# Two-layer modulated transformer backbone with gMLP and grouped-query attention

A Trainium2 kernel in Tile, and a series of changes to it. Each change is traced through the code, then its result is given.

The kernel takes 512 latent and 256 context tokens through FFN, gMLP, FFN, FFN and attention, and the latent ones alone through a last FFN, keeping the residual in six `z` tiles of 128 tokens each. TensorE multiplies operands that are mostly cut, as in `split`, into a high and a low part, with three matmuls for most products, into PSUM banks of 512 fp32. Weights flow from DRAM through `raw` tiles into at most six `w` tiles, in the fixed order of `weight_order`; `wlive` and `reserve` count the slots. After each sublayer `End` normalizes the blocks and builds the transposed, modulated input of the next one or, after the last, writes the output, while filler generators do side work between matmuls. Tile derives the semaphores from tile accesses, and `issue_after` and `Pinned` add ordering.

## The inputs

The reference program's inputs, by name, type and shape:

~~~text
x: float32 [1, 512, 1024]
c: float32 [1, 1024]
ctx: float32 [1, 256, 1024]
c_ctx: float32 [1024]
w_mod: float32 [2, 1024, 9216]
b_mod: float32 [2, 9216]
ln_g: float32 [2, 3, 1024]
ln_b: float32 [2, 3, 1024]
ffn_w_in: float32 [2, 2, 1024, 5632]
ffn_w_out: float32 [2, 2, 2816, 1024]
gmlp_w_in: float32 [1, 1024, 6144]
gmlp_ln_g: float32 [1, 3072]
gmlp_ln_b: float32 [1, 3072]
gmlp_w_s: float32 [1, 8, 128, 128]
gmlp_b_s: float32 [1, 8, 128]
gmlp_w_out: float32 [1, 3072, 1024]
attn_w_qkv: float32 [1, 1024, 1536]
attn_q_norm: float32 [1, 128]
attn_k_norm: float32 [1, 128]
attn_w_o: float32 [1, 1024, 1024]
~~~

## The kernel

This version passes the check below. Parts that the changes do not touch are left out, as marked.

~~~python
from contextlib import ExitStack, contextmanager, nullcontext
import concourse.bass as bass
import concourse.tile as tile
from concourse import bass_isa, mybir
from concourse.masks import make_identity
F32 = mybir.dt.float32
F32R = mybir.dt.float32r
AF = mybir.ActivationFunctionType
ALU = mybir.AluOpType
AX = mybir.AxisListType
P = 128
D = 1024
KD = D // P
LAT = 512
CTX = 256
NB_LAT = LAT // P
NB_CTX = CTX // P
NB = NB_LAT + NB_CTX
TOK = LAT + CTX
DEPTH = 2
N_MOD = 9
D_FF = 2816
GMLP_HALF = 3072
GMLP_CH = GMLP_HALF // P
GMLP_GROUPS = 8
HEAD_DIM = 128
N_HEADS = 8
N_KV = 2
GRID_W = 64
ALPHA = (2.0 * DEPTH) ** 0.25
LN_EPS = 1e-5
RMS_EPS = 1e-6
FFN_CHUNKS = [4, 3, 3, 4, 4, 4]
GMLP_CHUNKS = [3, 3, 3, 3, 3, 3, 2, 4]
W_BUFS = 6
RAW_BUFS = 3
MRAW_BUFS = 3
FILL_DELAY = 0
FFN_FILLS = [(4, 4), (4, 5), (0, 6), (0, 0)]
MOD_PLAN = [
# ... lines 41 to 48 left out
    def __init__(self, tc, engine):
        self.tc, self.engine = tc, engine
# ... lines 51 to 55 left out
class Backbone:
    def __init__(self, tc, io):
        self.tc, self.nc, self.io = tc, tc.nc, io
        nc = tc.nc
        self.pe, self.dve, self.act = Pinned(tc, nc.tensor), nc.vector, nc.scalar
        self.sp = Pinned(tc, nc.sync)
    def run(self):
        tc = self.tc
        with (
            tc.tile_pool(name="const", bufs=1) as self.const,
            tc.tile_pool(name="main", bufs=1) as self.main,
            tc.tile_pool(name="small", bufs=2) as self.small,
            tc.tile_pool(name="psum", bufs=8, space=bass.MemoryType.PSUM) as self.psum,
            tc.tile_pool(name="dram", bufs=1, space=bass.MemoryType.DRAM) as self.dram,
        ):
            self.body()
    def bank(self):
        return self.psum.tile([P, 512], F32, tag="ps", name="ps")
    def t3(self, *shape):
        return self.main.tile([P, *shape], F32, tag="t3", bufs=5, name="t3")
    def mid(self, *shape):
        return self.main.tile([P, *shape], F32R, tag="mid", bufs=4, name="mid")
    def sm(self, shape, name, bufs=4, dt=F32):
        if shape == [P]:
            name, bufs = "s512", 6
        elif shape == [2, P]:
            name, bufs = "s1024", 2
        return self.small.tile([P, *shape], dt, tag=name, name=name, bufs=bufs)
    def mm(self, out, lhsT, rhs, start, stop):
        self.pe.matmul(out, lhsT, rhs, start=start, stop=stop)
    def tp(self, out, in_):
        n = in_.shape[0]
        self.pe.transpose(out, in_, self.ident[0:n, 0:n])
    def split(self, hi, lo, src):
        i = self.act.copy(hi, src)
        self.dve.tensor_tensor(lo, src, hi.bitcast(F32), ALU.subtract)
        return i.ins
# ... lines 93 to 101 left out
    def weight_order(self):
        io = self.io
        seq = []
        def ffn(l, s):
            wi = io["ffn_w_in"][l, s].rearrange("(k p) f -> p k f", p=P)
            wo = io["ffn_w_out"][l, s]
            f0 = 0
            for n in FFN_CHUNKS:
                for f in range(f0, f0 + n):
                    for o in (0, D_FF):
                        seq.append(wi[:, :, o + f * P : o + f * P + P])
                for f in range(f0, f0 + n):
                    seq.append(wo[f * P : f * P + P, :])
                f0 += n
        ffn(0, 0)
        wi = io["gmlp_w_in"][0].rearrange("(k p) f -> p k f", p=P)
        for cc in range(GMLP_HALF // 512):
            for q in range(4):
                o = GMLP_HALF + cc * 512
                seq.append(wi[:, 2 * q : 2 * q + 2, o : o + 512])
        seq.append(wi[:, :, 0:P])
        j0 = 0
        for n in GMLP_CHUNKS:
            for j in range(j0 + 1, min(j0 + n + 1, GMLP_CH)):
                seq.append(wi[:, :, j * P : j * P + P])
            for j in range(j0, j0 + n):
                seq.append(io["gmlp_w_out"][0][j * P : j * P + P, :])
            j0 += n
        ffn(0, 1)
        ffn(1, 0)
        wq = io["attn_w_qkv"][0].rearrange("(k p) f -> p k f", p=P)
        for o in (1024, 0, 512):
            for q in range(4):
                seq.append(wq[:, 2 * q : 2 * q + 2, o : o + 512])
        for h in range(N_HEADS):
            seq.append(io["attn_w_o"][0][h * P : h * P + P, :])
        ffn(1, 1)
        self.wseq, self.wraw, self.wready, self.wlive, self.reserve = seq, [], [], 0, 0
    def load_raw(self, most=RAW_BUFS):
        while len(self.wraw) < most and self.wseq:
            src = self.wseq.pop(0)
            raw = self.main.tile([P, 1024], F32, tag="raw", bufs=RAW_BUFS, name="raw")
            dst = raw if len(src.shape) == 2 else raw[:, :].rearrange("p (a b) -> p a b", b=src.shape[2])
            self.sp.dma_start(dst, src)
            self.wraw.append(raw)
    def pump(self, most=9):
        self.load_raw()
        while self.wlive + self.reserve < W_BUFS and self.wraw and most:
            raw = self.wraw.pop(0)
            w = self.main.tile([P, 2, 1024], F32R, tag="w", bufs=W_BUFS, name="w")
            for c in self.cuts:
                self.split(w[:, 0, c], w[:, 1, c], raw[:, c])
            self.wready.append(w)
            self.wlive += 1
            self.load_raw()
            most -= 1
    def weights(self, n):
        while len(self.wready) < n:
            assert self.wlive + self.reserve < W_BUFS
            self.pump(1)
        out, self.wready = self.wready[:n], self.wready[n:]
        return out
    def release(self, n):
        self.wlive -= n
    def mod_raw(self):
        while len(self.mraw) < MRAW_BUFS and self.mseq:
            l, i, half, k = self.mseq.pop(0)
            o = i * D + half * 512
            raw = self.main.tile([P, 512], F32, tag="mraw", bufs=MRAW_BUFS, name="mraw")
            self.sp.dma_start(raw, self.io["w_mod"][l, k * P : k * P + P, o : o + 512])
            self.mraw.append(raw)
    def mod_unit(self, l, i):
# ... lines 174 to 176 left out
        if i % 3 == 2:
            gate = self.main.tile([P, 2, D], F32, tag="gate", bufs=1, name="gate")
        for half in range(2):
# ... lines 180 to 182 left out
            accs = [self.main.tile([P, 512], F32, tag="acc", bufs=2, name="acc") for _ in range(nconds)]
# ... lines 184 to 212 left out
    def fill(self):
        todo, self.pending = self.pending, []
        with self.tc.high_priority(offset=-FILL_DELAY), self.behind():
            for f in todo:
                f()
            next(self.filler, None)
    def fill_affine(self, n):
        with self.behind():
            for _ in range(n):
                next(self.affine_filler, None)
    @contextmanager
    def behind(self):
        with ExitStack() as stack:
            for i in (self.last_rstd, self.last_low):
                if i is not None:
                    stack.enter_context(self.tc.issue_after(i))
            yield
    def need(self, *units):
        for u in units:
            while u not in self.mod_done:
                self.fill()
    def need_affine(self):
        for _ in self.affine_filler:
            pass
    def mod_vectors(self, l, i, nconds, prev):
        dve = self.dve
        A = self.sm([2, KD], "modA", 2)
        B = self.sm([2, KD], "modB", 2)
# ... lines 241 to 254 left out
    def new_h(self, ctx=True):
        m = self.main
        self.hl = [m.tile([P, KD, LAT], F32R, tag="hA", bufs=2, name="hA") for _ in range(2)]
        if ctx:
            self.hc = [m.tile([P, KD, CTX], F32R, tag="hB", bufs=2, name="hB") for _ in range(2)]
    def hblock(self, b):
        return (self.hl, b * P, 0) if b < NB_LAT else (self.hc, (b - NB_LAT) * P, 1)
    def h_transposes(self, b, half):
        ps = self.bank()
        for kk in range(4):
            k = half * 4 + kk
            self.tp(ps[:, kk * P : kk * P + P], self.z[b][:, k * P : k * P + P])
        return ps
    def h_modulate(self, *parts):
        out = []
        for b, half, ps, on_dve in parts:
            h, o, c = self.hblock(b)
            h32 = self.t3(512)
            for kk in range(4):
                k = half * 4 + kk
                s = slice(kk * P, kk * P + P)
                sc, bi = self.A[:, c, k : k + 1], self.B[:, c, k : k + 1]
                if on_dve:
                    self.dve.tensor_scalar(h32[:, s], ps[:, s], sc, bi, ALU.mult, ALU.add)
                else:
                    self.act.activation(h32[:, s], ps[:, s], AF.Identity, bias=bi, scale=sc)
            ks = slice(half * 4, half * 4 + 4)
            out.append((h[0][:, ks, o : o + P], h[1][:, ks, o : o + P], h32[:, :].rearrange("p (k t) -> p k t", t=P)))
        lows = []
        for hi, lo, src in out:
            self.act.copy(hi, src)
            lows.append(
                lambda hi=hi, lo=lo, src=src: self.dve.tensor_tensor(lo, src, hi.bitcast(F32), ALU.subtract)
            )
        return lows
    def make_h(self, b):
        banks = [self.h_transposes(b, half) for half in range(2)]
        for low in self.h_modulate((b, 0, banks[0], False), (b, 1, banks[1], True)):
            self.last_low = low().ins
    def norm_stats(self, st):
        mv = self.sm([2], "mv")
        self.dve.bn_aggr(mv, st)
        return mv, self.rstd(mv[:, 1:2], 1)
    def norm_bias(self, mv, rs):
        nb = self.sm([1], "nb")
        self.dve.scalar_tensor_tensor(nb, mv[:, 0:1], -1.0, rs, ALU.mult, ALU.mult)
        return nb
    def ln_row(self, name, l, j):
        t = self.main.tile([P, D], F32, tag="gb", bufs=1, name="ln_row")
        self.sp.dma_start(t, self.io[name][l, j].unsqueeze(0).to_broadcast([P, D]))
        return t
    def affine(self, l, j, blocks):
        for name, op in (("ln_g", ALU.mult), ("ln_b", ALU.add)):
            row = self.ln_row(name, l, j)
            yield
            for b in range(blocks):
                for half in range(2):
                    s = slice(half * 512, half * 512 + 512)
                    z = self.z[b][:, s]
                    self.dve.scalar_tensor_tensor(z, row[:, s], ALPHA, z, ALU.mult, op)
                yield
    def accumulate(self, b, acts, ws, factor, st=None):
        n = len(acts)
        c = 0 if b < NB_LAT else 1
        banks = [self.bank(), self.bank()]
        order = [(half, f) for half in range(2) for f in range(n)]
        if b == 0:
            if st is None:
                order.sort(key=lambda x: x[1] == n - 1)
            else:
                order.insert(n + 1, order.pop(n - 1))
        for half, f in order:
            s = slice(half * 512, half * 512 + 512)
            ahi, alo = acts[f](b)
            w, ps = ws[f], banks[half]
            self.mm(ps, ahi, w[:, 0, s], f == 0, False)
            self.mm(ps, ahi, w[:, 1, s], False, False)
            self.mm(ps, alo, w[:, 0, s], False, f == n - 1)
        def add(half):
            s = slice(half * 512, half * 512 + 512)
            tmp = self.t3(512)
            self.dve.scalar_tensor_tensor(tmp, banks[half], factor, self.gate[:, c, s], ALU.mult, ALU.mult)
            self.dve.tensor_tensor(self.z[b][:, s], self.z[b][:, s], tmp, ALU.add)
            if st is not None:
                self.dve.bn_stats(st[:, half], self.z[b][:, s])
        return add
    def out_proj(self, acts, factor, nblocks, end=None):
        ws = self.weights(len(acts))
        self.pump()
# ... lines 344 to 350 left out
        self.release(len(acts))
    def hook(self):
        if self.hooks:
            self.hooks.pop(0)()
    def in_proj(self, out, w, h, ks=range(KD), cols=slice(None)):
        for k in ks:
            s = slice(k * P, k * P + P)
            self.mm(out[:, cols], w[:, 0, s], h[0][:, k, cols], k == 0, False)
            self.mm(out[:, cols], w[:, 0, s], h[1][:, k, cols], False, False)
            self.mm(out[:, cols], w[:, 1, s], h[0][:, k, cols], False, k == KD - 1)
    def act_of(self, m):
        return lambda b: (m[:, 0, b * P : b * P + P], m[:, 1, b * P : b * P + P])
    def in_projs(self, ctx):
        wg, wu = self.weights(2)
        def run():
            pg, pu, pc = self.bank(), self.bank(), None
            self.in_proj(pg, wg, self.hl)
            self.in_proj(pu, wu, self.hl)
            if ctx:
                pc = self.bank()
                self.in_proj(pc[:, 0:CTX], wg, self.hc)
                self.in_proj(pc[:, CTX : 2 * CTX], wu, self.hc)
            return pg, pu, pc
        return run
    def opening_latent(self):
        ws = [self.weights(2) for _ in range(2)]
        banks = [[self.bank() for _ in range(2)] for _ in range(2)]
        early, late = slice(0, 2 * P), slice(2 * P, LAT)
        def part(n, cols):
            for ps, w in zip(banks[n], ws[n]):
                self.in_proj(ps, w, self.hl, cols=cols)
        def first():
            part(0, early)
            self.hook()
            part(1, early)
            part(0, late)
            self.pump()
            return *banks[0], None
        def second():
            part(1, late)
            return *banks[1], None
        return [first, second]
    def opening(self):
        ws = [self.weights(2) for _ in range(2)]
        banks = [[self.bank() for _ in range(3)] for _ in range(2)]
        def context(n):
            for x in range(2):
                self.in_proj(banks[n][2][:, x * CTX : x * CTX + CTX], ws[n][x], self.hc)
        def first():
            for x in range(2):
                self.in_proj(banks[0][x], ws[0][x], self.hl)
                self.hook()
            self.in_proj(banks[1][0], ws[1][0], self.hl)
            context(0)
            self.pump()
            return banks[0]
        def second():
            self.in_proj(banks[1][1], ws[1][1], self.hl)
            context(1)
            return banks[1]
        return [first, second]
    def ffn(self, l, i, nblocks, end):
        ctx = nblocks > NB_LAT
        n = nblocks * P
        for ci, size in enumerate(FFN_CHUNKS):
            last = ci == len(FFN_CHUNKS) - 1
            acts = []
            for f in range(size):
                closing = f == size - 1
                if not self.begun:
                    if f or ci:
                        self.pump()
                    opening = self.opening if ctx else self.opening_latent
                    self.begun = opening() if self.hooks else [self.in_projs(ctx)]
                pg, pu, pc = self.begun.pop(0)()
                s = self.t3(n)
                m = self.mid(2, n)
                def glu(cols, g, u):
                    self.act.activation(s[:, cols], g, AF.Silu)
                    self.dve.tensor_tensor(s[:, cols], s[:, cols], u, ALU.mult)
                    self.split(m[:, 0, cols], m[:, 1, cols], s[:, cols])
                if ci == 0:
                    fills, affines = FFN_FILLS[f]
# ... lines 434 to 442 left out
                self.fill_affine(affines)
                acts.append(self.act_of(m))
            if ci == 0:
                self.need((l, i + 2))
                self.need_affine()
            self.out_proj(acts, 0.5, nblocks, end if last else None)
    def token_proj(self, blocks, evacuate, reserve=0, fills=1, between=None):
        ws = self.weights(4)
        self.reserve = reserve
        banks = {b: self.bank() for b in blocks}
        def part(q, b):
            h, o, _ = self.hblock(b)
            for kk in range(2):
                k = 2 * q + kk
                s = slice(kk * 512, kk * 512 + 512)
                hh, hl = h[0][:, k, o : o + P], h[1][:, k, o : o + P]
                self.mm(banks[b], hh, ws[q][:, 0, s], k == 0, False)
                self.mm(banks[b], hh, ws[q][:, 1, s], False, False)
                self.mm(banks[b], hl, ws[q][:, 0, s], False, k == KD - 1)
        if self.hooks:
            groups = [blocks[:2], blocks[2:4], blocks[4:]]
        elif between is not None:
            groups = [blocks[:3], blocks[3:]]
            self.hooks = [between]
        else:
            groups = [blocks]
        for group in groups:
            for q in range(4):
                for b in group:
                    part(q, b)
                    if q == 3:
                        evacuate(b, banks[b])
                if group is groups[-1]:
                    self.release(1)
                    if q < 3:
                        self.pump()
                        for _ in range(fills):
                            self.fill()
                            self.fill_affine(1)
            self.hook()
        self.pump()
    def gmlp(self, l, i, nblocks, end):
        nc, io, dve, act = self.nc, self.io, self.dve, self.act
        CC = GMLP_HALF // 512
        spill = [self.dram.tile([TOK, 512], F32, name=f"v_spill{cc}") for cc in range(CC)]
        vst = [self.const.tile([P, CC, 6], F32, name=f"vst{b}") for b in range(NB)]
        def group(g):
            wg = self.sm([P], "w_s", 2)
            self.sp.dma_start(wg, io["gmlp_w_s"][0, g])
# ... lines 492 to 505 left out
        def fetch(j):
            if j < GMLP_CH:
                vr = self.t3(NB, P)
                src = spill[j // 4][:, (j % 4) * P : (j % 4) * P + P].rearrange("(b p) c -> p b c", p=P)
                self.sp.dma_start(vr, src)
                vraw.append(vr)
# ... lines 512 to 539 left out
        var = self.const.tile([P, NB], F32, name="v_var")
        mean = self.const.tile([P, NB], F32, name="v_mean")
# ... lines 542 to 547 left out
        nb = self.const.tile([P, NB], F32, name="v_nb")
        dve.scalar_tensor_tensor(nb, mean, -1.0, rs, ALU.mult, ALU.mult)
        def spatial(vn, wT):
            mix = []
            for bb in range(NB // 2):
                ps = self.bank()
                for h in range(2):
                    b = 2 * bb + h
                    o = ps[:, h * 2 * P : (h + 1) * 2 * P]
                    self.mm(o, vn[:, 0, b], wT, True, False)
                    self.mm(o, vn[:, 1, b], wT, False, True)
                mix.append(ps)
            return mix
        def project():
            (wu,) = self.weights(1)
            pu, pc = self.bank(), self.bank()
            self.in_proj(pu, wu, self.hl)
            self.in_proj(pc[:, 0:CTX], wu, self.hc)
            self.release(1)
            return pu, pc
        vns = [normed(3)]
        j0 = 0
        for n in GMLP_CHUNKS:
            acts = []
            for j in range(j0, j0 + n):
                g = j // 3
                if j % 3 == 0:
                    if j:
                        grp = grp_next
                    following = group(g + 1) if g + 1 < GMLP_GROUPS else iter((None, None, None))
                wT, r, bs = grp
                grp_next = next(following)
                vn = vns.pop(0)
                if not j:
                    us = [project(), project()]
                mix = spatial(vn, wT)
                if j and j + 1 < GMLP_CH:
                    us.append(project())
                pu, pc = us.pop(0)
                fetch(j + 2)
                closing = j == j0 + n - 1
                base = self.sm([P], "base", 2)
                dve.scalar_tensor_tensor(base, r, self.sguT[:, GMLP_CH + j : GMLP_CH + j + 1], bs, ALU.mult, ALU.add)
                gain = self.sguT[:, j : j + 1]
                S = self.t3(NB, P)
# ... lines 593 to 644 left out
    def attention(self, l, i, nblocks, end):
# ... lines 646 to 655 left out
        self.rope_t = self.main.tile([P, NB_LAT, 2, 64], F32, tag="gb", bufs=1, name="rope_t")
# ... lines 657 to 664 left out
        def q_proj(half, **kw):
            if half:
                self.wlive += 1
            tag, bufs = ("w", W_BUFS) if half else ("hB", 2)
            q = self.main.tile([P, NB_LAT, 4, P], F32, tag=tag, bufs=bufs, name="q_tok")
            q_tok.append(q)
            self.token_proj(
                range(NB_LAT),
                lambda b, ps: act.copy(q[:, b], ps[:, :].rearrange("p (h d) -> p h d", d=P)),
                1 + half,
                **kw,
            )
        def q_norm(half, b):
            q = q_tok[half][:, b]
            self.rms(q, 4, self.qk_gain[:, 0])
            self.rope(q, 4, b, nc.gpsimd if half else dve)
        def q_transposed(half, b):
            if half:
                dst = [qT1[:, x, :, b * P : b * P + P] for x in range(2)]
            else:
                o = slice((b % 2) * P, (b % 2) * P + P)
                dst = [qT0[:, :, b * P : b * P + P], qT0_lo[b // 2][:, :, o]]
            for h in range(4):
                qT_of[4 * half + h, b] = [d[:, h] for d in dst]
            self.transposed([q_tok[half][:, b, h] for h in range(4)], dst)()
        def k_transposed(x):
            for b0 in (0, 3):
                self.transposed(
                    [ks[b0 // 3][:, b, x * P : x * P + P] for b in range(3)],
                    [
                        kT[x][:, t, b0 * P : (b0 + 3) * P].rearrange("p (n t) -> p n t", t=P)
                        for t in range(2)
                    ],
                )()
# ... lines 699 to 705 left out
        def scores(n):
            h, b = units[n]
            qh, ql = qT_of[h, b]
            k = kT[h // 4]
            sc = [self.bank(), self.bank()]
            mx = self.sm([2], "mx")
            for half in range(2):
                c = slice(half * 384, half * 384 + 384)
                o = sc[half][:, 0:384]
                self.mm(o, qh, k[:, 0, c], True, False)
                self.mm(o, qh, k[:, 1, c], False, False)
                self.mm(o, ql, k[:, 0, c], False, True)
                dve.tensor_reduce(mx[:, half : half + 1], o, AX.X, ALU.max)
            nm = self.sm([1], "nm")
            dve.tensor_scalar(nm, mx[:, 0:1], mx[:, 1:2], -scale, ALU.max, ALU.mult)
            return sc, nm
        def softmax(sc, nm):
            p = self.t3(2, 384)
            su = self.sm([2], "su")
            for half in range(2):
                act.activation(
                    p[:, half], sc[half][:, 0:384], AF.Exp, bias=nm, scale=scale,
                    accum_out=su[:, half : half + 1],
                )
            ri = self.sm([1], "ri")
            dve.tensor_tensor(ri, su[:, 0:1], su[:, 1:2], ALU.add)
            dve.reciprocal(ri, ri)
            act.mul(p, p, ri)
            return p[:, :, :].rearrange("p a b -> p (a b)")
        GROUPS = ((0, 4), (4, NB))
# ... lines 736 to 745 left out
        def values(pr):
            h, b = units[2 * pr]
            v = vv[h // 4]
            po = self.bank()[:, 0 : 2 * P]
            for t0, t1 in ((0, 3), (3, NB)):
                for t in range(t0, t1):
                    g = GROUPS[t >= 4][0]
                    ph, pl = [pT[pr % 2][g][:, x, t - g] for x in range(2)]
                    self.mm(po, v[:, 0, t], ph, t == 0, False)
                    self.mm(po, v[:, 0, t], pl, False, False)
                    self.mm(po, v[:, 1, t], ph, False, t == NB - 1)
                if t1 < NB:
                    yield
            if b == 0 and (h % 2 == 0 or h == 7):
                new_o(h)
            c = slice(b * P, b * P + 2 * P)
            self.split(o_t[h][:, 0, c], o_t[h][:, 1, c], po)
            yield
        def new_o(h):
            if h < 4:
                self.wlive += 1
                self.reserve -= 1
                assert self.wlive <= W_BUFS
            tag, bufs = (("w", W_BUFS), ("hB", 2), ("z", NB))[max(0, h // 2 - 1)]
            n = 1 if tag == "z" else 2
            o = self.main.tile([P, 2, n, LAT], F32R, tag=tag, bufs=bufs, name="o_t")
            for x in range(n):
                o_t[h + x] = o[:, :, x]
        def outputs(kv):
            return [
                lambda b, o=o_t[4 * kv + h]: (o[:, 0, b * P : b * P + P], o[:, 1, b * P : b * P + P])
                for h in range(4)
            ]
        def first_scores():
            k_transposed(0)
            for b in range(2):
                q_transposed(0, b)
            for n in range(AHEAD):
                state[n] = softmax(*scores(n))
        AHEAD = 3
        state = {}
        q_proj(0)
        qT0 = self.main.tile([P, 4, LAT], F32R, tag="hB", bufs=2, name="qT0")
        qT0_lo = [self.main.tile([P, 4, 2 * P], F32R, tag="z", bufs=NB, name="qT0_lo") for _ in range(2)]
        for b in range(NB_LAT):
            q_norm(0, b)
        q_proj(1, between=first_scores)
        k_transposed(1)
        for b in (2, 3):
            q_transposed(0, b)
        self.need((l, i + 2))
        qT1 = self.main.tile([P, 2, 4, LAT], F32R, tag="hA", bufs=2, name="qT1")
        pA = self.main.tile([P, 4 * D], F32R, tag="hA", bufs=2, name="pT")
        pB = self.main.tile([P, 2, 4, 2 * P], F32R, tag="hB", bufs=2, name="pT")
        whole = pA[:, 0 : 3 * D].rearrange("p (x t c) -> p x t c", x=2, t=NB)
        rest = pA[:, 3 * D : 4 * D].rearrange("p (x t c) -> p x t c", x=2, t=2)
        pT = [{0: whole[:, :, 0:4], 4: whole[:, :, 4:NB]}, {0: pB, 4: rest}]
        out_at = {14: (0,), 16: (1,), 18: (2, 3)}
        queue = []
        self.cuts = [slice(0, 512), slice(512, D)]
        def step():
            if queue and next(queue[0], self) is self:
                queue.pop(0)
                step()
        for n in range(len(units)):
            if n < 12 and n % 3 == 1:
                q_norm(1, n // 3)
            if n + AHEAD < len(units):
                sc = scores(n + AHEAD)
                todo = probs(n, state.pop(n))
                for f in todo:
                    f()
# ... lines 818 to 828 left out
            for b in out_at.get(n, ()):
                if b == 0:
                    wo = self.weights(4)
                    acts = outputs(0)
                add = self.accumulate(b, acts, wo, 1.0)
                add(0)
                add(1)
                if b == NB_LAT - 1:
                    self.release(6)
            if n % 2:
                self.pump(1)
        wo = self.weights(4)
        self.cuts = [slice(0, D)]
        def closing(b, st):
            if b == 1:
                while queue:
                    step()
            return self.accumulate(b, outputs(1), wo, 1.0, st)
        end.run(NB_LAT, closing)
        self.release(4)
    def setup(self):
        nc, io, const = self.nc, self.io, self.const
        self.ident = const.tile([P, P], F32, name="ident")
        make_identity(nc, self.ident)
        one = const.tile([P, 1], F32, name="one")
        nc.gpsimd.memset(one, 1.0)
        self.mhalf = const.tile([P, 1], F32, name="mhalf")
        nc.gpsimd.memset(self.mhalf, -0.5)
        self.cs = const.tile([P, 2 * KD], F32, name="cs")
        self.modT = [const.tile([P, 2, N_MOD * KD], F32, name=f"modT{l}") for l in range(DEPTH)]
        self.lnT = const.tile([P, 2, DEPTH * 3 * KD], F32, name="lnT")
        self.sguT = const.tile([P, 2 * GMLP_CH], F32, name="sguT")
        self.qk_gain = const.tile([P, 2, P], F32, name="qk_gain")
        self.ones = const.tile([P, P], F32R, name="ones")
        rowsof = lambda ap: ap.rearrange("(k p) -> k p", p=P)
        def columns(dst, srcs, func=None):
            rows = self.sm([P], "rows", 2)
            n = 0
            for s in map(rowsof, srcs):
                self.sp.dma_start(rows[n : n + s.shape[0], :], s)
                n += s.shape[0]
            def finish():
                ps = self.bank()
                self.tp(ps[:, 0:n], rows[0:n, :])
                if func is None:
                    self.dve.tensor_copy(dst, ps[:, 0:n])
                else:
                    self.act.activation(dst, ps[:, 0:n], func)
            return finish
        self.bT = const.tile([P, 2 * KD], F32, name="bT")
        steps = [
            columns(self.cs, [io["c"][0], io["c_ctx"]], AF.Silu),
            columns(self.bT, [io["b_mod"][0, 0 : 2 * D]]),
        ]
        self.dve.tensor_copy(self.ones, one[:, :].to_broadcast([P, P]))
        for f in steps:
            f()
        self.csr = const.tile([P, KD, 4], F32R, name="csr")
        cs = self.cs[:, :].rearrange("p (c k) -> p k c", k=KD)
        self.last_split = self.split(self.csr[:, :, 0:2], self.csr[:, :, 2:4], cs)
        self.brow = const.tile([P, 512], F32, name="brow")
        nc.gpsimd.memset(self.brow, 0.0)
        self.z = [self.main.tile([P, D], F32, tag="z", bufs=NB, name="z") for _ in range(NB)]
        def rest():
            steps = [columns(self.lnT[:, t], [io[name].rearrange("l j d -> (l j d)")]) for t, name in enumerate(("ln_g", "ln_b"))]
            steps.append(columns(self.sguT, [io["gmlp_ln_g"][0], io["gmlp_ln_b"][0]]))
            for t, name in enumerate(("attn_q_norm", "attn_k_norm")):
                self.sp.dma_start(self.qk_gain[:, t], io[name].to_broadcast([P, P]))
            yield
            for f in steps:
                f()
                yield
            for b in range(NB):
                self.act.mul(self.z[b], self.z[b], ALPHA)
                yield
        self.affine_filler = rest()
    def start(self):
        io, act, dve = self.io, self.act, self.dve
        wm = io["w_mod"][0].rearrange("(k p) f -> p k f", p=P)
        Q = D // 4
        self.new_h()
        A = self.A = self.sm([2, KD], "modA", 2)
        B = self.B = self.modT[0][:, :, 0:KD]
        raws = []
        def load(q):
            for i in (1, 0):
                for kh in range(2):
                    raw = self.main.tile([P, 4, Q], F32, tag="mid", bufs=4, name="mod_raw")
                    o = i * D + q * Q
                    self.sp.dma_start(raw, wm[:, 4 * kh : 4 * kh + 4, o : o + Q])
                    raws.append(raw)
        def load_x(q):
            for b in range(NB_LAT):
                c = slice(q * Q, q * Q + Q)
                self.sp.dma_start(self.z[b][:, c], io["x"][0, b * P : b * P + P, c])
        def gemv(q):
            row = self.bank()
            for n in range(2):
                for kh in range(2):
                    w = self.main.tile([P, 2, 4, Q], F32R, tag="w", bufs=W_BUFS, name="mod_w")
                    self.split(w[:, 0], w[:, 1], raws.pop(0))
                    for kk in range(4):
                        k = 4 * kh + kk
                        o = row[0:4, n * Q : n * Q + Q]
                        self.mm(o, self.csr[:, k], w[:, 0, kk], k == 0, False)
                        self.mm(o, self.csr[:, k], w[:, 1, kk], False, k == KD - 1)
            rs = self.t3(512)
            act.copy(rs[0:4, :], row[0:4, :])
            return rs
        def vectors(q, rs):
            ps = self.bank()
            for x in range(4):
                self.tp(ps[:, 4 * x : 4 * x + 4], rs[0:4, x * P : x * P + P])
            ks = slice(2 * q, 2 * q + 2)
            for n, i in enumerate((1, 0)):
                js = slice(i * KD + 2 * q, i * KD + 2 * q + 2)
                m = self.modT[0][:, :, js]
                view = ps[:, 8 * n : 8 * n + 8].rearrange("p (k s c) -> p s c k", s=2, c=2)
                dve.tensor_tensor(m, view[:, 0], self.bT[:, js].unsqueeze(1).to_broadcast([P, 2, 2]), ALU.add)
                dve.tensor_tensor(m, view[:, 1], m, ALU.add)
                if i:
                    dve.tensor_scalar(A[:, :, ks], m, 1.0, None, ALU.add)
        def affine(on_act, dst, src, c, k):
            if on_act:
                act.activation(dst, src, AF.Identity, bias=B[:, c, k : k + 1], scale=A[:, c, k : k + 1])
            else:
                dve.tensor_scalar(dst, src, A[:, c, k : k + 1], B[:, c, k : k + 1], ALU.mult, ALU.add)
        def latent(q):
            banks = [self.bank(), self.bank()]
            for x, ps in enumerate(banks):
                for b in range(NB_LAT):
                    k = 2 * q + x
                    self.tp(ps[:, b * P : b * P + P], self.z[b][:, k * P : k * P + P])
            def finish():
                for x, ps in enumerate(banks):
                    k = 2 * q + x
                    h32 = self.t3(LAT)
                    affine(x == 0, h32, ps, 0, k)
                    self.split(self.hl[0][:, k], self.hl[1][:, k], h32)
            return finish
        def context(q):
            ps = self.bank()
            for x in range(2):
                for b in range(NB_CTX):
                    k = 2 * q + x
                    o = x * CTX + b * P
                    self.tp(ps[:, o : o + P], self.z[NB_LAT + b][:, k * P : k * P + P])
            h32 = self.t3(2, CTX)
            for x in range(2):
                affine(x == 0, h32[:, x], ps[:, x * CTX : x * CTX + CTX], 1, 2 * q + x)
            ks = slice(2 * q, 2 * q + 2)
            self.split(self.hc[0][:, ks], self.hc[1][:, ks], h32)
        tiles = []
        def project(n, q0, q1):
            if n == len(tiles):
                tiles.append((self.weights(2), [self.bank(), self.bank()]))
            for w, ps in zip(*tiles[n]):
                self.in_proj(ps, w, self.hl, range(2 * q0, 2 * q1))
        load(0)
        with self.tc.issue_after(self.last_split):
            rs = gemv(0)
        load_x(0)
        load(1)
        self.load_raw(2)
        load_x(1)
        finish = latent(0)
        vectors(0, rs)
        finish()
        for q in range(4):
            if q < 3:
                rs = gemv(q + 1)
                if q == 0:
                    self.load_raw(2)
                if q < 2:
                    load(q + 2)
                    load_x(q + 2)
                else:
                    for b in range(NB_CTX):
                        self.last_load = self.sp.dma_start(self.z[NB_LAT + b], io["ctx"][0, b * P : b * P + P]).ins
            project(0, q, q + 1)
            if q < 3:
                finish = latent(q + 1)
                vectors(q + 1, rs)
                finish()
            if q:
                project(1, 0 if q == 1 else q, q + 1)
            if q >= 2:
                context(2 * q - 4)
                context(2 * q - 3)
        def rest(ws, banks):
            pc = self.bank()
            for x in range(2):
                self.in_proj(pc[:, x * CTX : x * CTX + CTX], ws[x], self.hc)
            return *banks, pc
        self.begun = [lambda t=t: rest(*t) for t in tiles]
        self.sp = self.nc.sync
    def body(self):
        self.weight_order()
        self.mseq, self.mraw, self.pending, self.hooks = [], [], [], []
        self.mod_done = set()
        self.last_rstd = self.last_low = None
        self.cuts = [slice(0, D)]
        self.setup()
        self.start()
        plan = [
            (self.ffn, 0, 0, NB),
            (self.gmlp, 0, 3, NB),
            (self.ffn, 0, 6, NB),
            (self.ffn, 1, 0, NB),
            (self.attention, 1, 3, NB),
            (self.ffn, 1, 6, NB_LAT),
        ]
        for n, (f, l, i, nblocks) in enumerate(plan):
            self.set_fillers(n)
            end = End(self, l, i // 3, plan[n + 1] if n + 1 < len(plan) else None)
            with self.tc.issue_after(self.last_load) if n == 0 else nullcontext():
                f(l, i, nblocks, end)
class End:
    def __init__(self, k, l, j, nxt):
        self.k, self.l, self.j, self.nxt = k, l, j, nxt
    def begin(self):
# ... lines 1050 to 1060 left out
        k.new_h(blocks > NB_LAT)
    def run(self, nblocks, accumulate):
        self.begin()
        (self.last if self.nxt is None else self.inner)(nblocks, accumulate)
    def inner(self, nblocks, accumulate):
        k = self.k
        lows = []
        for b in range(nblocks):
# ... lines 1069 to 1076 left out
            if 0 < b <= NB_LAT:
# ... lines 1078 to 1083 left out
                else:
                    lows += k.h_modulate((b - 1, 0, banks[0], False))
                    nb = k.norm_bias(mv, rs)
                    lows.pop(0)()
                    lows += k.h_modulate((b - 1, 1, banks[1], False))
            else:
                nb = k.norm_bias(mv, rs)
            if not final:
                k.act.activation(k.z[b], k.z[b], AF.Identity, bias=nb, scale=rs)
        for f in lows:
            f()
        if nblocks == NB_LAT:
            k.hooks = [lambda: k.make_h(NB_LAT - 1)]
        if self.nxt[3] > NB_LAT:
            k.hooks = [lambda b=b: k.make_h(b) for b in range(NB_LAT, NB)]
        k.affine_filler = k.affine(self.l, self.j, NB if self.l == 0 else NB_LAT)
    def last(self, nblocks, accumulate):
        k = self.k
        late = None
        k.dve = Pinned(k.tc, k.nc.vector)
        for b in range(nblocks):
            st = k.sm([2, 6], "st")
            add = accumulate(b, st)
            add(0)
            add(1)
            mv, rs = k.norm_stats(st)
            if late:
                late()
            nb = k.norm_bias(mv, rs)
            def late(b=b, rs=rs, nb=nb):
                cut = 512 if b < nblocks - 1 else 640
                for eng, s in ((k.dve, slice(0, cut)), (k.nc.gpsimd, slice(cut, D))):
                    z = k.z[b][:, s]
                    if b == nblocks - 1 and eng is k.dve:
                        eng.tensor_scalar(z, z, rs, nb, ALU.mult, ALU.add)
                    else:
                        k.act.activation(z, z, AF.Identity, bias=nb, scale=rs)
                    eng.tensor_tensor(z, z, self.g[:, s], ALU.mult)
                    eng.tensor_tensor(z, z, self.b[:, s], ALU.add)
                    k.sp.dma_start(k.io["out"][0, b * P : b * P + P, s], z)
        late()
def backbone(tc, io):
    Backbone(tc, io).run()
_INS = [
    "x", "c", "ctx", "c_ctx", "w_mod", "b_mod", "ln_g", "ln_b", "ffn_w_in", "ffn_w_out",
    "gmlp_w_in", "gmlp_ln_g", "gmlp_ln_b", "gmlp_w_s", "gmlp_b_s", "gmlp_w_out",
    "attn_w_qkv", "attn_q_norm", "attn_k_norm", "attn_w_o",
]
def rope_table():
    import numpy as np
    quarter = HEAD_DIM // 4
    freqs = (10000.0 ** (-np.arange(quarter, dtype=np.float32) / np.float32(quarter))).astype(np.float32)
    t = np.arange(LAT)
# ... lines 1137 to 1139 left out
def kernel(**inputs):
# ... lines 1141 to 1145 left out
    for name in _INS + ["rope"]:
        a = rope_table() if name == "rope" else np.ascontiguousarray(inputs[name])
        arrays[f"in_{name}_dram"] = a
        io[name] = nc.dram_tensor(
            f"in_{name}_dram", a.shape, mybir.dt.from_np(a.dtype), kind="ExternalInput"
        ).ap()
    io["out"] = nc.dram_tensor("out_0_dram", (1, LAT, D), F32, kind="ExternalOutput").ap()
# ... lines 1153 to 1157 left out
~~~

## The check

Each version is built for the chip and then run in the instruction-level simulator with its race detector on. The run must end, and the outputs must be finite and agree with the reference within bounds. A version can fail by a data race (a PSUM bank conflict among them), a semaphore race, a deadlock, NaN or inf, wrong values, a read of memory that it has not written, or a refusal by the build. The simulator fills memory that was never written with NaN and refuses most reads of bytes that still belong to an earlier tile. Tile gives a tile its slot at its first write; tiles of one tag take their slots in the order in which the code first writes them, while other ready work may be reordered; a deadlock over slots is found when the kernel is built.

## Change 1, to the kernel above

~~~diff
--- before.py
+++ after.py
@@ -1,4 +1,4 @@
-from contextlib import ExitStack, contextmanager, nullcontext
+from contextlib import nullcontext
 import concourse.bass as bass
 import concourse.tile as tile
 from concourse import bass_isa, mybir
@@ -119,10 +119,9 @@
             for q in range(4):
                 o = GMLP_HALF + cc * 512
                 seq.append(wi[:, 2 * q : 2 * q + 2, o : o + 512])
-        seq.append(wi[:, :, 0:P])
         j0 = 0
         for n in GMLP_CHUNKS:
-            for j in range(j0 + 1, min(j0 + n + 1, GMLP_CH)):
+            for j in range(j0, j0 + n):
                 seq.append(wi[:, :, j * P : j * P + P])
             for j in range(j0, j0 + n):
                 seq.append(io["gmlp_w_out"][0][j * P : j * P + P, :])
@@ -220,13 +219,8 @@
         with self.behind():
             for _ in range(n):
                 next(self.affine_filler, None)
-    @contextmanager
     def behind(self):
-        with ExitStack() as stack:
-            for i in (self.last_rstd, self.last_low):
-                if i is not None:
-                    stack.enter_context(self.tc.issue_after(i))
-            yield
+        return self.tc.issue_after(self.last_rstd) if self.last_rstd is not None else nullcontext()
     def need(self, *units):
         for u in units:
             while u not in self.mod_done:
@@ -290,7 +284,7 @@
     def make_h(self, b):
         banks = [self.h_transposes(b, half) for half in range(2)]
         for low in self.h_modulate((b, 0, banks[0], False), (b, 1, banks[1], True)):
-            self.last_low = low().ins
+            low()
     def norm_stats(self, st):
         mv = self.sm([2], "mv")
         self.dve.bn_aggr(mv, st)
@@ -319,10 +313,7 @@
         banks = [self.bank(), self.bank()]
         order = [(half, f) for half in range(2) for f in range(n)]
         if b == 0:
-            if st is None:
-                order.sort(key=lambda x: x[1] == n - 1)
-            else:
-                order.insert(n + 1, order.pop(n - 1))
+            order.insert(n - 1, order.pop(n))
         for half, f in order:
             s = slice(half * 512, half * 512 + 512)
             ahi, alo = acts[f](b)
@@ -581,7 +572,7 @@
                 if not j:
                     us = [project(), project()]
                 mix = spatial(vn, wT)
-                if j and j + 1 < GMLP_CH:
+                if j > 1:
                     us.append(project())
                 pu, pc = us.pop(0)
                 fetch(j + 2)
@@ -782,7 +773,7 @@
                 q_transposed(0, b)
             for n in range(AHEAD):
                 state[n] = softmax(*scores(n))
-        AHEAD = 3
+        AHEAD = 2
         state = {}
         q_proj(0)
         qT0 = self.main.tile([P, 4, LAT], F32R, tag="hB", bufs=2, name="qT0")
@@ -917,7 +908,6 @@
                     o = i * D + q * Q
                     self.sp.dma_start(raw, wm[:, 4 * kh : 4 * kh + 4, o : o + Q])
                     raws.append(raw)
-        def load_x(q):
             for b in range(NB_LAT):
                 c = slice(q * Q, q * Q + Q)
                 self.sp.dma_start(self.z[b][:, c], io["x"][0, b * P : b * P + P, c])
@@ -987,10 +977,8 @@
         load(0)
         with self.tc.issue_after(self.last_split):
             rs = gemv(0)
-        load_x(0)
+        self.load_raw(2)
         load(1)
-        self.load_raw(2)
-        load_x(1)
         finish = latent(0)
         vectors(0, rs)
         finish()
@@ -1001,7 +989,6 @@
                     self.load_raw(2)
                 if q < 2:
                     load(q + 2)
-                    load_x(q + 2)
                 else:
                     for b in range(NB_CTX):
                         self.last_load = self.sp.dma_start(self.z[NB_LAT + b], io["ctx"][0, b * P : b * P + P]).ins
@@ -1026,7 +1013,7 @@
         self.weight_order()
         self.mseq, self.mraw, self.pending, self.hooks = [], [], [], []
         self.mod_done = set()
-        self.last_rstd = self.last_low = None
+        self.last_rstd = None
         self.cuts = [slice(0, D)]
         self.setup()
         self.start()
~~~

This change drops `last_low` from `behind`, reorders the GMLP weights in `weight_order` with the matching `project()` test, reorders block 0 in `accumulate`, sets `AHEAD` to 2, and merges `load_x` into `load`. Two things are to be checked: whether `project()` and `out_proj` receive weights in the order `weight_order` queues them, and whether each bank in `accumulate` still gets its start matmul first and stop matmul last.

`load_raw` pops `wseq` from the front, `pump` appends to `wready`, and `weights` slices from its front, so tiles leave in queue order. Each chunk now queues input columns `j0` to `j0 + n - 1`, then its n output rows. At j = 0, `us = [project(), project()]` takes columns 0 and 1. `if j > 1:` adds none at j = 1 and one at each j from 2 to 23, 24 in all. After j = 2, columns 0 to 2 are consumed and rows 0 to 2 are next for `ws = self.weights(len(acts))`. From then on each j takes its own column, so later chunks match too.

Index n of `order` is (1, 0); `order.insert(n - 1, order.pop(n))` puts it just ahead of (0, n - 1). Within each half f still runs 0 to n - 1, so start comes first and stop last. The halves are separate `self.bank()` tiles. The Trainium skill's PSUM page confines a start's clearing of written-bits to its own bank, so half 0 keeps its partial sum.

Verdict: it passes the check.

Result: the version passed the check.

## Change 2, to the kernel above

~~~diff
--- before.py
+++ after.py
@@ -802,7 +802,6 @@
         pT = [{0: whole[:, :, 0:4], 4: whole[:, :, 4:NB]}, {0: pB, 4: rest}]
         out_at = {14: (0,), 16: (1,), 18: (2, 3)}
         queue = []
-        self.cuts = [slice(0, 512), slice(512, D)]
         def step():
             if queue and next(queue[0], self) is self:
                 queue.pop(0)
@@ -835,10 +834,10 @@
                 add(1)
                 if b == NB_LAT - 1:
                     self.release(6)
+                    self.reserve = 2
             if n % 2:
                 self.pump(1)
         wo = self.weights(4)
-        self.cuts = [slice(0, D)]
         def closing(b, st):
             if b == 1:
                 while queue:
~~~

This change leaves `self.cuts` at one full-width slice during attention and sets `self.reserve` to 2 after `release(6)`. Two things are to be checked: whether `wlive + reserve` stays below `W_BUFS` whenever a later `weights` call, in attention or the last `ffn`, must still pump, and whether every `w` tile pumped in the loop has all 1024 columns split into its high and low parts.

`outputs(0)` reads `o_t[0]` to `o_t[3]`, so `new_o` has charged two `w` tiles and taken `reserve` from 2 to 0; `wo = self.weights(4)` takes four more that `pump` charged. `pump` and the assert in `new_o` cap `wlive` at 6, so it is exactly 6 and `self.release(6)` leaves 0. With `self.reserve = 2`, `pump(1)` stops at four tiles, all of them ready ones. The `weights(4)` after the loop therefore finds its four tiles ready and pumps none, and `self.release(4)` returns them. In the last `ffn`, `opening_latent` takes 2 + 2; its second call pumps at 3 + 2 or lower. A later pair is 2 tiles and an output chunk at most 4 by `FFN_CHUNKS`, and each is released after use (a pair in lines left out), so neither asks for more than the four that 6 - 2 leaves.

`body` sets `self.cuts = [slice(0, D)]` with D = 1024, and a `w` tile is `[P, 2, 1024]`. One `split` per tile thus writes every column of both parts from `raw`, and no column is read unwritten.

Verdict: it passes the check.

Result: the version passed the check.

## Change 3, to the kernel above

~~~diff
--- before.py
+++ after.py
@@ -65,12 +65,24 @@
             tc.tile_pool(name="const", bufs=1) as self.const,
             tc.tile_pool(name="main", bufs=1) as self.main,
             tc.tile_pool(name="small", bufs=2) as self.small,
-            tc.tile_pool(name="psum", bufs=8, space=bass.MemoryType.PSUM) as self.psum,
             tc.tile_pool(name="dram", bufs=1, space=bass.MemoryType.DRAM) as self.dram,
         ):
-            self.body()
+            with ExitStack() as self.psum_stack:
+                self.psum_layout(0)
+                self.body()
+    def psum_layout(self, pairs):
+        self.psum_stack.close()
+        pool = self.tc.tile_pool(name=f"psum{pairs}", bufs=8 - 2 * pairs, space=bass.MemoryType.PSUM)
+        self.psum, self.pairs = self.psum_stack.enter_context(pool), pairs
     def bank(self):
         return self.psum.tile([P, 512], F32, tag="ps", name="ps")
+    def pair(self):
+        return self.psum.tile([P, 1024], F32, tag="pp", bufs=self.pairs, name="pp")
+    def banks(self, paired):
+        if paired and self.pairs:
+            ps = self.pair()
+            return [ps[:, 0:512], ps[:, 512:1024]]
+        return [self.bank(), self.bank()]
     def t3(self, *shape):
         return self.main.tile([P, *shape], F32, tag="t3", bufs=5, name="t3")
     def mid(self, *shape):
@@ -316,7 +328,7 @@
     def accumulate(self, b, acts, ws, factor, st=None):
         n = len(acts)
         c = 0 if b < NB_LAT else 1
-        banks = [self.bank(), self.bank()]
+        banks = self.banks(False)
         order = [(half, f) for half in range(2) for f in range(n)]
         if b == 0:
             if st is None:
@@ -363,7 +375,7 @@
     def in_projs(self, ctx):
         wg, wu = self.weights(2)
         def run():
-            pg, pu, pc = self.bank(), self.bank(), None
+            (pg, pu), pc = self.banks(True), None
             self.in_proj(pg, wg, self.hl)
             self.in_proj(pu, wu, self.hl)
             if ctx:
@@ -374,7 +386,7 @@
         return run
     def opening_latent(self):
         ws = [self.weights(2) for _ in range(2)]
-        banks = [[self.bank() for _ in range(2)] for _ in range(2)]
+        banks = [self.banks(True) for _ in range(2)]
         early, late = slice(0, 2 * P), slice(2 * P, LAT)
         def part(n, cols):
             for ps, w in zip(banks[n], ws[n]):
@@ -392,7 +404,7 @@
         return [first, second]
     def opening(self):
         ws = [self.weights(2) for _ in range(2)]
-        banks = [[self.bank() for _ in range(3)] for _ in range(2)]
+        banks = [[*self.banks(True), self.bank()] for _ in range(2)]
         def context(n):
             for x in range(2):
                 self.in_proj(banks[n][2][:, x * CTX : x * CTX + CTX], ws[n][x], self.hc)
@@ -449,7 +461,7 @@
     def token_proj(self, blocks, evacuate, reserve=0, fills=1, between=None):
         ws = self.weights(4)
         self.reserve = reserve
-        banks = {b: self.bank() for b in blocks}
+        banks = {}
         def part(q, b):
             h, o, _ = self.hblock(b)
             for kk in range(2):
@@ -466,7 +478,11 @@
             self.hooks = [between]
         else:
             groups = [blocks]
-        for group in groups:
+        for n, group in enumerate(groups):
+            for x in range(0, len(group), 2):
+                two = group[x : x + 2]
+                ps = [self.bank()] if len(two) == 1 else self.banks(x == 0)
+                banks.update(zip(two, ps))
             for q in range(4):
                 for b in group:
                     part(q, b)
@@ -560,7 +576,7 @@
             return mix
         def project():
             (wu,) = self.weights(1)
-            pu, pc = self.bank(), self.bank()
+            pu, pc = self.banks(True)
             self.in_proj(pu, wu, self.hl)
             self.in_proj(pc[:, 0:CTX], wu, self.hc)
             self.release(1)
@@ -756,24 +772,21 @@
                     self.mm(po, v[:, 1, t], ph, False, t == NB - 1)
                 if t1 < NB:
                     yield
-            if b == 0 and (h % 2 == 0 or h == 7):
-                new_o(h)
-            c = slice(b * P, b * P + 2 * P)
-            self.split(o_t[h][:, 0, c], o_t[h][:, 1, c], po)
-            yield
-        def new_o(h):
-            if h < 4:
+            if h % 2 == 0 and b == 0:
                 self.wlive += 1
                 self.reserve -= 1
                 assert self.wlive <= W_BUFS
-            tag, bufs = (("w", W_BUFS), ("hB", 2), ("z", NB))[max(0, h // 2 - 1)]
-            n = 1 if tag == "z" else 2
-            o = self.main.tile([P, 2, n, LAT], F32R, tag=tag, bufs=bufs, name="o_t")
-            for x in range(n):
-                o_t[h + x] = o[:, :, x]
+                o_t[h // 2] = self.main.tile([P, 2, 2, LAT], F32R, tag="w", bufs=W_BUFS, name="o_t")
+            o = o_t[h // 2]
+            c = slice(b * P, b * P + 2 * P)
+            self.split(o[:, 0, h % 2, c], o[:, 1, h % 2, c], po)
+            yield
         def outputs(kv):
             return [
-                lambda b, o=o_t[4 * kv + h]: (o[:, 0, b * P : b * P + P], o[:, 1, b * P : b * P + P])
+                lambda b, o=o_t[2 * kv + h // 2], x=h % 2: (
+                    o[:, 0, x, b * P : b * P + P],
+                    o[:, 1, x, b * P : b * P + P],
+                )
                 for h in range(4)
             ]
         def first_scores():
@@ -782,13 +795,14 @@
                 q_transposed(0, b)
             for n in range(AHEAD):
                 state[n] = softmax(*scores(n))
-        AHEAD = 3
+        AHEAD, PAIRS = 3, 2
         state = {}
         q_proj(0)
         qT0 = self.main.tile([P, 4, LAT], F32R, tag="hB", bufs=2, name="qT0")
         qT0_lo = [self.main.tile([P, 4, 2 * P], F32R, tag="z", bufs=NB, name="qT0_lo") for _ in range(2)]
         for b in range(NB_LAT):
             q_norm(0, b)
+        self.psum_layout(PAIRS)
         q_proj(1, between=first_scores)
         k_transposed(1)
         for b in (2, 3):
@@ -839,6 +853,7 @@
                 self.pump(1)
         wo = self.weights(4)
         self.cuts = [slice(0, D)]
+        self.psum_layout(0)
         def closing(b, st):
             if b == 1:
                 while queue:
@@ -898,6 +913,7 @@
             for f in steps:
                 f()
                 yield
+            self.dve.tensor_scalar(self.qk_gain[:, 0], self.qk_gain[:, 0], HEAD_DIM ** -0.5, None, ALU.mult)
             for b in range(NB):
                 self.act.mul(self.z[b], self.z[b], ALPHA)
                 yield
@@ -981,7 +997,7 @@
         tiles = []
         def project(n, q0, q1):
             if n == len(tiles):
-                tiles.append((self.weights(2), [self.bank(), self.bank()]))
+                tiles.append((self.weights(2), self.banks(True)))
             for w, ps in zip(*tiles[n]):
                 self.in_proj(ps, w, self.hl, range(2 * q0, 2 * q1))
         load(0)
~~~

This change reopens the PSUM pool around attention with paired banks, keeps every `o_t` under tag `w`, and multiplies `qk_gain[:, 0]` by `HEAD_DIM ** -0.5`. Two things are to be checked: whether each score is scaled by `HEAD_DIM ** -0.5` exactly once, given `scale` in `scores` and `softmax`, and whether no bank from the old pool, such as `po` in a queued `values`, is used after `psum_layout` closes it.

`scores` folds the factor into `nm` by `-scale`, and `softmax` applies `scale=scale` inside `AF.Exp`; the diff touches neither, and the kernel it changes needs no other factor. The added `tensor_scalar` in `rest` multiplies `qk_gain[:, 0]`, loaded from `attn_q_norm`, by `HEAD_DIM ** -0.5`, which is 128 ** -0.5, about 0.088. `fill_affine` exhausts that generator in the first `ffn`, so `self.rms(q, 4, self.qk_gain[:, 0])` uses the reduced gain for every head. Each score is then scaled twice. The row maximum shrinks with it, so each exponent is the right one divided by about 11.3.

At the second place, `psum_layout(PAIRS)` follows `q_proj(0)`, whose banks are evacuated at `q == 3`. `psum_layout(0)` stands ahead of the `while queue:` drain, so a suspended `values` could hold an old `po` there. By then every score has passed through `softmax` with the factor applied twice, so the values are wrong whatever that `po` holds. The flatter attention weights average `v` wrongly, and the output takes wrong values.

Verdict: it gives wrong values.

Result: the version gave wrong values.

~~~text
output 0 (1, 512, 1024): relative error 1.249e-01 (under 2e-2 is asked for); farthest at (0, 404, 265): 3.0717787742614746 for 1.4032275676727295
~~~
